# A change to a kernel

A Trainium2 kernel in raw Bass. Each change is traced through the code before it is run; then its result is given, and at the end why.

## The inputs

From the reference program:

~~~python
D_MODEL = 1024
BATCH = 1
SEQ = 256
DEPTH = 2
MEM_LEN = 256
MLA_HEADS = 8
MLA_NOPE_DIM = 64
MLA_ROPE_DIM = 32
MLA_V_DIM = 64
Q_LORA_RANK = 384
KV_LORA_RANK = 256
ROPE_THETA = 10000.0
DIL_HEADS = 8
DIL_HEAD_DIM = 64
DIL_PATTERNS = ((128, 1), (512, 4), (2048, 16))
N_BUCKETS = 32
MAX_DISTANCE = 2048
X_HEADS = 4
X_HEAD_DIM = D_MODEL // X_HEADS
D_FF = 4 * D_MODEL
Q_BLOCK = 128
EPS = 1e-6
MLA_WIDTH = MLA_HEADS * MLA_V_DIM
DIL_WIDTH = DIL_HEADS * DIL_HEAD_DIM
MIX_WIDTH = MLA_WIDTH + DIL_WIDTH
MLA_QK_DIM = MLA_NOPE_DIM + MLA_ROPE_DIM
IN_WIDTH = Q_LORA_RANK + KV_LORA_RANK + MLA_ROPE_DIM + 3 * DIL_WIDTH
DEPTH_2 = 1
D_MIX = D_MODEL
HEAD_DIM = 64
SG_WIDTH = D_MIX // 2
SG_GROUPS = SG_WIDTH // HEAD_DIM
SG_CHUNK = 128
NSA_WIDTH = D_MIX - SG_WIDTH
NSA_HEADS = NSA_WIDTH // HEAD_DIM
NSA_KV_HEADS = 2
NSA_GROUP = NSA_HEADS // NSA_KV_HEADS
KV_WIDTH = NSA_KV_HEADS * HEAD_DIM
N_BRANCH = 3
CMP_BLOCK = 32
CMP_STRIDE = 16
CMP_HIDDEN = 256
SLC_BLOCK = 64
def setup_inputs(seed=0):
    out = dict(first_inputs(seed))
    for name, value in second_inputs(seed + 1).items():
        if name != "x":
            out[name + "_2"] = value
    return out
def setup_inputs(seed=0):
    import zlib
    import numpy as np
    out = dict(_drawn_inputs(seed))
    spreads = {}
    factors = {'norm_mix_g_2': 2.695,
     'sg_ln_g_2': 8.0,
     'sg_ln_b_2': 8.0,
     'sg_b_2': 2.82,
     'q_norm_g_2': 8.0,
     'k_norm_g_2': 8.0,
     'cmp_b1_2': 8.0,
     'cmp_b2_2': 8.0,
     'mix_out_g_2': 3.217,
     'norm_mem_g_2': 8.0,
     'mem_kv_norm_g_2': 8.0,
     'mem_q_norm_g_2': 8.0,
     'mem_k_norm_g_2': 8.0,
     'norm_ffn_g_2': 7.173}
    for name, (base, spread) in spreads.items():
        noise = np.random.default_rng([zlib.crc32(name.encode()), seed]).standard_normal(out[name].shape)
        drawn = base * np.exp(spread * noise) if base else spread * noise
        out[name] = __import__('jax').numpy.asarray(drawn.astype(out[name].dtype))
    for name, factor in factors.items():
        out[name] = (out[name] * factor).astype(out[name].dtype)
    return out
~~~

## The kernel

This version passes the check below. Parts that the changes do not touch are left out, as marked.

~~~python
from contextlib import ExitStack
import numpy as np
import concourse.bass as bass
from concourse import mybir
F32 = mybir.dt.float32
F32R = mybir.dt.float32r
I32 = mybir.dt.int32
ALU = mybir.AluOpType
ACT = mybir.ActivationFunctionType
AX = mybir.AxisListType
P = 128
T = 256
TI = T // P
D = 1024
KD = D // P
EPS = 1e-6
DEPTH = 2
# ... lines 18 to 24 left out
HEADS = 8
# ... lines 26 to 33 left out
C_IDENT, C_SEL, C_BLOCK, C_CAUSAL = 0, 128, 256, 384
C_ONEHOT = 640
C_COL = 1152
C_CMP = 1160
C_PART = 1224
C_END = 1228
# ... lines 40 to 76 left out
N_MIX, N_MEM, N_KV, N_FFN, N_B1, N_MQ, N_MK, N_SGB, N_Q, N_K, N_B2, N_POS, N_ROWS = (
    0, 8, 16, 24, 32, 36, 37, 38, 46, 47, 50, 52, 84)
N_CMP = 15
# ... lines 80 to 91 left out
TE_ORDER = (
# ... lines 93 to 100 left out
    + [("slab", s) for s in range(20, 24)] + [("stat", 2), ("pair", 24), ("stat", 3), ("slab", 26),
     ("scores", 12), ("scores", 13), ("slab", 27), ("turn", 12), ("turn", 13), ("scores", 14), ("scores", 15),
     ("pv", 12), ("pv", 13), ("turn", 14), ("turn", 15),
     ("half", 28), ("pv", 14), ("pv", 15), ("half", 29), ("rest", 28), ("rest", 29), ("slab", 30), ("slab", 31),
     ("stat", 4), ("pair", 32), ("stat", 5)]
# ... lines 106 to 128 stand in the diff
    + [("out", 0)] + [("slab", s) for s in range(51, 55)] + [("out", 1)] + [("slab", s) for s in range(55, 59)]
# ... lines 130 to 157 left out
def bank_uses_2():
    uses = []
    for kind, n in TE_ORDER_2:
# ... lines 161 to 172 left out
        elif kind == "cpv":
# ... lines 174 to 181 stand in the diff
def o_bank_2(u):
    if u < 12:
# ... lines 184 to 190 stand in the diff
    "step", "y_evac", "cin", "cin_lo", "sgw_masked", "mem_inv", "hs_rstd", "hs_done", "ch_rows", "ch_evac", "ch_poly", "ch_g",
    "ch_lo", "kc_evac", "neg_rstd", "g_poly", "g_out", "ln_center", "ln_done", "vblk", "c_biased", "c_ready",
# ... lines 193 to 206 left out
    for first, name, signal, done in ((12, "xk", "xkv_evac", 1), (16, "xv", "xkv_evac", 5), (20, "mix", "a_evac", 1),
                                      (24, "xq", "z_evac", 17), (28, "xo", "a_evac", 5)):
# ... lines 209 to 216 left out
    for kind, n in TE_ORDER:
        if kind in ("slab", "half"):
# ... lines 219 to 252 left out
def build(nc, A, out):
    ctx = ExitStack()
    with ctx:
        def sem(name):
            return ctx.enter_context(nc.semaphore(name))
        def sb(name, shape, dt=F32, on=ctx):
            return on.enter_context(nc.sbuf_tensor(name, shape, dt))
# ... lines 260 to 267 left out
        cst = sb("cst", [P, C_END])
        toep = sb("toep", [P, HEADS, T])
        rope = sb("rope", [P, T])
# ... lines 271 to 279 left out
        root = sb("root", [P, 2 * T + 64])
# ... lines 281 to 283 left out
        row_inv = sb("row_inv", [P, 48])
        small = sb("small", [P, 16])
# ... lines 286 to 289 left out
        with early:
            q_t = sb("q_t", [P, HEADS, T], on=early)
            k_t = sb("k_t", [P, HEADS, T], on=early)
            v_mla = sb("v_mla", [P, TI, 512], on=early)
            v_dil = sb("v_dil", [P, TI, 512], on=early)
# ... lines 295 to 297 left out
            kx_t = sb("kx_t", [P, KD, T], on=early)
            vx = sb("vx", [P, TI, D], on=early)
            head_sq = sb("head_sq", [P, 2, 512], on=early)
# ... lines 301 to 305 left out
        sig = {name: sem(name) for name in PER}
# ... lines 307 to 321 left out
        once = {name: sem("b2_" + name) for name in ONCE}
        def value(name, layer, n):
            return layer * PER[name] + (n + (PER[name] if name in CREDIT else 0))
        ident = cst[:, C_IDENT:C_IDENT + P]
        sel = cst[:, C_SEL:C_SEL + P]
        ones = sb("ones", [P, P])
        causal = cst[:, C_CAUSAL:C_CAUSAL + T]
        eps = cst[:, C_COL + 4:C_COL + 5]
        def twice(ap):
            return ap.unsqueeze(1).broadcast_to([ap.shape[0], 2, T])
        def halves(bank):
            return bank.rearrange("p (a t) -> p a t", a=2)
# ... lines 334 to 416 left out
        def split_hi(act, layer, s):
            loads = s // RAW + 1 + (second(layer) and s >= 3)
            act.wait_ge(raw_loaded[s % RAW], layer * (16 * 32) + 16 * loads)
            if 64 * layer + s >= RING:
                act.wait_ge(sig["slab_used"], value("slab_used", layer, s - RING + 1))
            pieces = split_views_2 if second(layer) else split_views
            views = pieces(s if s < 64 else 0, w_hi[:, slot(layer, s)], raw[:, s % RAW])
            for n, (d, r) in enumerate(views):
                ins = act.activation(d, r, ACT.Copy)
            ins.then_inc(sig["slab_hi"], 1)
        def split_lo(dve, layer, s):
            dve.wait_ge(sig["slab_hi"], value("slab_hi", layer, s + 1))
            sp = s if s < 64 else 0
            pieces = split_views_2 if second(layer) else split_views
            for (d, r), (h, _) in zip(pieces(sp, w_lo[:, slot(layer, s)], raw[:, s % RAW]),
                                      pieces(sp, w_hi[:, slot(layer, s)], raw[:, s % RAW])):
                ins = dve.tensor_tensor(d, r, h.bitcast(F32), ALU.subtract)
            ins.then_inc(sig["slab_lo"], 1)
# ... lines 435 to 441 left out
        def bank(use, layer=0):
            return banks[(INDEX_2 if second(layer) else INDEX)[use] % N_BANKS]
# ... lines 444 to 543 left out
        def v2(name, n):
            return value(name, DEPTH, n)
# ... lines 546 to 552 left out
        ch_x, ch_y, ch_z = rope[:, 0:120], rope_q[:, 0:120], rope_k[:, 0:120]
        ln_rows = flat(toep)[:, 0:1024].rearrange("p (b n) -> p b n", b=2)
# ... lines 555 to 559 left out
        gates = rope[:, 128:176].rearrange("p (i h b) -> p i h b", i=TI, b=3)
        coef = rope[:, 176:224].rearrange("p (b i h) -> p b i h", b=3, i=TI)
        c_max, c_sum = rope_q[:, 128:144], rope_q[:, 144:160]
        ln_stat, mem_stat = rope_q[:, 176:182], rope_q[:, 182:186]
        ab_stat, neg_rstd = rope_q[:, 186:190], rope_q[:, 190:192]
        c_p = flat(qk_dil)[:, 0:512].rearrange("p (v a) -> p v a", v=2)
        c_pt = flat(qk_dil)[:, 512:1024].rearrange("p (v i t) -> p v i t", v=2, i=TI)
        c_z = flat(qk_dil)[:, 1024:1280].rearrange("p (v a) -> p v a", v=2)
# ... lines 568 to 573 stand in the diff
        block = ctx.enter_context(nc.Block())
        @block.sync
        def _(sp):
            for name in CREDIT:
                sp.sem_inc(sig[name], PER[name])
            sp.dma_start(ident, A["shape_constants"][:, C_IDENT:C_IDENT + P]).then_inc(i_load["ident"], 16)
            sp.dma_start(q_t[:, :, :].rearrange("p a b -> p (a b)").rearrange("p (i n) -> p i n", i=TI),
                         A["x"][0].rearrange("(i p) n -> p i n", p=P)).then_inc(i_load["x"], 16)
            sp.dma_start(k_t[:, :, :].rearrange("p a b -> p (a b)").rearrange("p (i n) -> p i n", i=TI),
                         A["mem"][0].rearrange("(i p) n -> p i n", p=P)).then_inc(i_load["mem"], 16)
# ... lines 584 to 681 left out
        def _(act):
# ... lines 683 to 732 left out
            def load_table(func):
                act.activation(small[:, 12:13], eps, func)
# ... lines 735 to 756 left out
            def causal_exps(layer, u):
                i, heads, kt = (unit_2 if second(layer) else unit)(u % 6)
                exps(layer, u, len(heads), P * kt, 16 * (u // 6) + 8 * i + heads[0], step=heads.step)
# ... lines 760 to 766 left out
            def turned_out(layer, u):
                act.wait_ge(sig["p_turned"], value("p_turned", layer, u + 1))
                if u >= PT_RING:
                    act.wait_ge(sig["pv"], value("pv", layer, u - PT_RING + 1))
                act.activation(p_t[:, u % PT_RING, :], bank(f"turn{u}", layer)[:, :], ACT.Copy)\
                    .then_inc(sig["pt_a"], 1)
# ... lines 773 to 915 left out
                split_hi(act, layer, 66)
# ... lines 917 to 927 stand in the diff
                act.wait_ge(once["ch_poly"], kind + 1)
                act.activation(ch_y[:, c], ch_z[:, c], ACT.Tanh, scale=GELU_B).then_inc(once["ch_tanh"], 1)
                act.wait_ge(once["ch_g"], kind + 1)
                act.activation(ch_hi[:, c], ch_z[:, c], ACT.Copy, scale=0.5).then_inc(once["ch_hi"], 1)
            def gelu_in(b):
                dst = (v_dil if b < 2 else vx)[:, :, 256 * (b % 2):256 * (b % 2) + 256]
                act.wait_ge(sig["slab_used"], v2("slab_used", 12 + b))
# ... lines 935 to 942 left out
            def gelu_tanh(b):
                act.wait_ge(once["g_poly"], b + 1)
                act.activation(gelu_part[b % 2], gelu_part[b % 2], ACT.Tanh, scale=GELU_B)\
                    .then_inc(once["g_tanh"], 1)
            def ab_squares(n):
                if n:
                    act.wait_ge(once["ab_var"], n)
                src = (a_tok if n < 2 else b_tok)[:, n % 2]
                act.activation(flat(rstd_c), src, ACT.Square, accum_out=ab_stat[:, n:n + 1])\
                    .then_inc(once["ab_var"], 1)
            def ab_root(n):
                act.wait_ge(once["ab_var"], 2 * n + 2)
                c = slice(2 * n, 2 * n + 2)
                act.activation(ab_stat[:, c], ab_stat[:, c], ACT.Sqrt, scale=1.0 / 512, bias=eps)\
                    .then_inc(once["ab_root"], 1)
            eps_64, eps_128, eps_4 = (cst[:, C_COL + c:C_COL + c + 1] for c in (5, 6, 7))
# ... lines 959 to 967 left out
            act.activation(mem_stat[:, 0:2], mem_stat[:, 0:2], ACT.Sqrt, scale=1.0 / D, bias=eps)\
                .then_inc(once["mem_root"], 1)
# ... lines 970 to 1021 stand in the diff
                    .then_inc(once["ln_var"], 1)
# ... lines 1023 to 1068 stand in the diff
                def ready(k):
# ... lines 1070 to 1077 left out
            root_of(DEPTH, 1, "stat1", T)
# ... lines 1079 to 1086 stand in the diff
            for u in (13, 15):
                turned_out(DEPTH, u)
# ... lines 1089 to 1108 left out
        def _(dve):
# ... lines 1110 to 1164 left out
            def bias_and_max(layer, u):
# ... lines 1166 to 1181 left out
            def turned_out(layer, u):
                dve.wait_ge(sig["p_turned"], value("p_turned", layer, u + 1))
                if u >= PT_RING:
                    dve.wait_ge(sig["pv"], value("pv", layer, u - PT_RING + 1))
                dve.tensor_copy(p_t[:, u % PT_RING, :], bank(f"turn{u}", layer)[:, :]).then_inc(sig["pt_v"], 1)
# ... lines 1187 to 1427 left out
            def then_next(ins):
# ... lines 1429 to 1439 stand in the diff
                        rr = rr.rearrange("p (a t) -> p a t", a=dst.shape[1])
                    ins = dve.scalar_tensor_tensor(dst, src, g_2[:, gain:gain + 1], rr, ALU.mult, ALU.mult)
                ins.then_inc(once["hs_done"], 1)
            def key_value(n):
                dve.wait_ge(sig["slab_used"], v2("slab_used", n + 2))
                b = bank(f"y{n + 1}", DEPTH)
                dve.tensor_tensor(k_t[:, n, :], b[:, 0:T], rstd[:, 0:T], ALU.mult)
                dve.tensor_tensor(v_mla[:, :, P * n:P * n + P], b[:, T:2 * T].rearrange("p (i c) -> p i c", i=TI),
                                  rstd[:, T:T + TI].unsqueeze(2).broadcast_to([P, TI, P]), ALU.mult)\
                    .then_inc(once["y_evac"], 1)
            def queries(n):
                dve.wait_ge(sig["slab_used"], v2("slab_used", n + 4))
                dve.tensor_tensor(q_t[:, 2 * n:2 * n + 2, :], halves(bank(f"y{n + 3}", DEPTH)[:, :]),
                                  twice(rstd[:, 0:T]), ALU.mult).then_inc(once["y_evac"], 1)
# ... lines 1454 to 1460 stand in the diff
                dve.tensor_tensor(x.rearrange("p (a n) -> p a n", a=2),
                                  bank(f"cht{kind}", DEPTH)[:, 0:60].rearrange("p (a n) -> p a n", a=2),
                                  g_2[:, N_B1 + 2 * kind:N_B1 + 2 * kind + 2].unsqueeze(2).broadcast_to([P, 2, 30]),
                                  ALU.add).then_inc(once["ch_evac"], 1)
                dve.wait_ge(once["ch_evac"], kind + 1)
# ... lines 1466 to 1471 stand in the diff
                dve.scalar_tensor_tensor(ch_lo[:, c], z, 0.5, ch_hi[:, c].bitcast(F32), ALU.mult, ALU.subtract)\
                    .then_inc(once["ch_lo"], 1)
            def gelu_poly(b):
                part = gelu_part[b % 2]
                x = (v_dil if b < 2 else vx)[:, :, 256 * (b % 2):256 * (b % 2) + 256]
                dve.wait_ge(once["g_square"], b + 1)
                then_next(dve.tensor_scalar(part, part, GELU_A, 1.0, ALU.mult, ALU.add))
                dve.tensor_tensor(part, part, x, ALU.mult).then_inc(once["g_poly"], 1)
            def gelu_out(b):
                x = (v_dil if b < 2 else vx)[:, :, 256 * (b % 2):256 * (b % 2) + 256]
                dve.wait_ge(once["g_tanh"], b + 1)
                dve.scalar_tensor_tensor(x, gelu_part[b % 2], 1.0, x, ALU.add, ALU.mult).then_inc(once["g_out"], 1)
            def per_head(ap):
                return ap.rearrange("p (h d) -> p h d", h=HEADS)
            def branch(i, o, weights, first):
                dst = b_tok[:, i] if first else o_tok[:, i, :]
                return dve.tensor_tensor(per_head(dst), per_head(o), weights.unsqueeze(2).broadcast_to([P, HEADS, 64]),
                                         ALU.mult)
            def attention_out(b):
# ... lines 1491 to 1501 left out
            def update(b, after, n, done, count):
                pair = x_t[:, 2 * b:2 * b + 2, :]
# ... lines 1504 to 1523 left out
            ins.then_inc(once["y_evac"], 1)
            dve.wait_ge(once["y_evac"], 1)
# ... lines 1526 to 1533 left out
            split_lo(dve, DEPTH, 4)
# ... lines 1535 to 1540 stand in the diff
            dve.tensor_tensor(cin_lo, cin, cin_hi.bitcast(F32), ALU.subtract).then_inc(once["cin_lo"], 1)
# ... lines 1542 to 1564 stand in the diff
                .then_inc(once["kc_evac"], 1)
            for v in range(2):
# ... lines 1567 to 1621 stand in the diff
                dve.tensor_tensor(c_p[:, v].rearrange("p (i j n) -> p i j n", i=TI, j=4),
                                  bank(f"cscores{v}", DEPTH)[:, 0:256].rearrange("p (i j n) -> p i j n", i=TI, j=4),
                                  cst[:, C_CMP:C_CMP + 64].rearrange("p (i n) -> p i n", i=TI).unsqueeze(2)
                                  .broadcast_to([P, TI, 4, 32]), ALU.add).then_inc(once["c_biased"], 1)
                dve.wait_ge(once["c_biased"], v + 1)
                then_next(dve.tensor_reduce(m, p3, AX.X, ALU.max, negate=True))
# ... lines 1628 to 1642 stand in the diff
            then_next(dve.tensor_scalar(c_sum, c_sum, 0.5, None, ALU.max))
            then_next(dve.reciprocal(c_sum, c_sum))
            for i in range(TI):
                ins = dve.tensor_tensor(coef[:, 0, i].rearrange("p (v j) -> p v j", v=2),
# ... lines 1647 to 1658 stand in the diff
                                  g_2[:, N_SGB:N_SGB + 8].unsqueeze(2).broadcast_to([P, 8, 64]), ALU.add)\
                    .then_inc(once["sgu_evac"], 1)
# ... lines 1661 to 1685 stand in the diff
                dve.wait_ge(once["ab_root"], n + 1)
                then_next(dve.reciprocal(ab_stat[:, c], ab_stat[:, c]))
                src = a_tok if n == 0 else b_tok
                for i in range(TI):
                    dve.scalar_tensor_tensor(src[:, i], src[:, i], ab_stat[:, 2 * n + i:2 * n + i + 1], out_gain[:, n],
# ... lines 1691 to 1701 stand in the diff
                update(b, "w", 0, "slab_used", 20 + b)
# ... lines 1703 to 1707 left out
            for n in range(2):
                dve.wait_ge(sig["slab_used"], v2("slab_used", 24 + n))
# ... lines 1710 to 1717 stand in the diff
                dve.tensor_reduce(neg_max[:, c:c + 2], halves(bank(f"scores{u}", DEPTH)[:, :]), AX.X, ALU.max,
# ... lines 1719 to 1746 left out
        def _(pe):
# ... lines 1748 to 1788 left out
            def stat(layer, n):
# ... lines 1790 to 1830 left out
            def scores(layer, u):
# ... lines 1832 to 1866 left out
            def pv(layer, u):
# ... lines 1868 to 1894 left out
            def slab(layer, s):
# ... lines 1896 to 1972 left out
            def pair(layer, s):
# ... lines 1974 to 1989 left out
            def stat_2(n):
# ... lines 1991 to 1994 left out
                    sum_tokens(DEPTH, b, n, False)
# ... lines 1996 to 2004 stand in the diff
                for m in range(2):
                    ins = pe.transpose(b[:, 30 * m:30 * m + 30], ch_rows[:, kind, P * m:P * m + P], ident[0:30, 0:30])
                ins.then_inc(once["ch_turned"], 1)
            def turn_token_weights(n):
# ... lines 2009 to 2012 left out
                ins.then_inc(once["sgw_turned"], 1)
            def turn_memory(n):
# ... lines 2015 to 2113 left out
            def slab_2(s):
# ... lines 2115 to 2178 left out
                elif s < 43:
                    wait = None
                    if s == 15:
                        def wait(k):
                            pe.wait_ge(sig["act_lo"], v2("act_lo", 8 + k + 1))
                    b = open_bank(pe, DEPTH, names[0])
                    if s == 19:
                        pe.wait_ge(sig["o_lo"], v2("o_lo", 4))
                    columns_slab(pe, DEPTH, s, b, *(o_parts if 19 <= s < 23 else act_parts), ready=wait)
                else:
                    n, c = divmod(s - 43, 4)
                    b = open_bank(pe, DEPTH, names[0]) if c == 0 else bank(f"down{n}", DEPTH)
                    if n == 0:
                        pe.wait_ge(sig["h_lo"], v2("h_lo", 4 * c + 4))
                    down_slab(DEPTH, s, b, c)
# ... lines 2194 to 2200 stand in the diff
            for kind, n in TE_ORDER_2:
# ... lines 2202 to 2220 left out
~~~

## The check

Each version is built for the chip and then run in the instruction-level simulator with its race detector on. The run must end, and the outputs must be finite and agree with the reference within bounds. A version can fail by a data race, a semaphore race, a deadlock, NaN or inf, wrong values, a read of memory that it has not written, or a refusal by the build. The simulator fills memory that was never written with NaN and refuses most reads of bytes that still belong to an earlier tile.

## Change 1, to the kernel above

~~~diff
--- before.py
+++ after.py
@@ -106,23 +106,20 @@
     + [("slab", s) for s in range(34, 64)] + [("stat", 6)])
 WARM = {("pair", 0): ("z0", 4), ("pair", 24): ("xq0", 3),
         ("pair", 32): ("up0", 3), }
-WARM_2 = {("pair", 0): ("y0", 4), ("hs", 1): ("hs1", 2), ("cht", 0): ("cht0", 3), ("slab", 9): ("gates", 10), ("slab", 10): ("kc", 4),
-          ("hs", 3): ("hs3", 3), ("slab", 11): ("g0", 2), ("pv", 1): ("g2", 3), ("scores", 8): ("scores8", 6),
-          ("mem", 2): ("mem2", 2), ("ot", 2): ("ot2", 10), ("slab", 19): ("w0", 2), ("hs", 6): ("hs6", 6),
-          ("scores", 12): ("scores12", 14), ("slab", 25): ("mo0", 2)}
+WARM_2 = {("pair", 0): ("y0", 4), ("ot", 2): ("ot2", 2), ("slab", 19): ("w0", 2), ("hs", 6): ("hs6", 6), ("hb", 6): ("hs6", 2),
+          ("scores", 12): ("scores12", 4), ("slab", 25): ("mo0", 2)}
 TE_ORDER_2 = (
-    [("pair", 0), ("stat", 0), ("slab", 2), ("slab", 3), ("slab", 4), ("hs", 0), ("sgw", 0), ("sgw", 1),
-     ("slab", 5), ("slab", 6), ("hs", 1), ("hs", 2), ("slab", 7), ("cht", 0), ("slab", 8), ("slab", 9), ("cht", 1),
-     ("slab", 10), ("hs", 3)]
-    + [("scores", u) for u in range(4)] + [("slab", 11), ("slab", 12), ("turn", 0), ("scores", 4), ("turn", 1),
-     ("pv", 0), ("scores", 5), ("turn", 2), ("pv", 1), ("slab", 13), ("turn", 3), ("pv", 2), ("turn", 4), ("pv", 3),
-     ("slab", 14), ("turn", 5), ("pv", 4), ("pv", 5)]
-    + [("vturn", 0), ("cscores", 0), ("cscores", 1)] + [("mem", b) for b in range(4)]
-    + [("scores", u) for u in range(6, 10)] + [("slab", 15), ("sgu", 0), ("sgu", 1), ("slab", 16), ("hs", 4), ("hs", 5),
-     ("cturn", 0), ("cpv", 0), ("cpv", 1), ("turn", 6), ("scores", 10), ("turn", 7), ("pv", 6), ("scores", 11),
-     ("turn", 8), ("pv", 7), ("slab", 17), ("turn", 9), ("pv", 8), ("turn", 10), ("pv", 9), ("turn", 11), ("pv", 10),
-     ("pv", 11), ("slab", 18)] + [("ot", b) for b in range(4)]
-    + [("slab", s) for s in range(19, 23)] + [("pair", 23), ("stat", 1), ("hs", 6), ("hs", 7)]
+    [("pair", 0), ("stat", 0), ("slab", 2), ("slab", 3), ("slab", 4), ("hs", 0), ("hs", 1), ("sgw", 0), ("sgw", 1),
+     ("slab", 5), ("hb", 0), ("hb", 1), ("hs", 2), ("slab", 6), ("hb", 2), ("cht", 0), ("slab", 7),
+     ("scores", 0), ("scores", 1), ("slab", 8), ("scores", 2), ("cht", 1), ("scores", 3), ("slab", 9), ("turn", 0), ("turn", 1),
+     ("slab", 10), ("scores", 4), ("pv", 0), ("scores", 5), ("pv", 1), ("turn", 2), ("turn", 3), ("slab", 11),
+     ("pv", 2), ("pv", 3), ("turn", 4), ("turn", 5), ("hs", 3), ("slab", 12), ("pv", 4), ("pv", 5), ("scores", 6),
+     ("scores", 7), ("vturn", 0), ("cscores", 0), ("slab", 13), ("cscores", 1), ("scores", 8), ("scores", 9), ("turn", 6)]
+    + [("mem", b) for b in range(4)] + [("slab", 14), ("scores", 10), ("turn", 7), ("pv", 6), ("pv", 7), ("cturn", 0),
+     ("slab", 15), ("cpv", 0), ("cpv", 1), ("scores", 11), ("turn", 8), ("turn", 9), ("slab", 16), ("hs", 4), ("pv", 8),
+     ("pv", 9), ("turn", 10), ("turn", 11), ("sgu", 0), ("sgu", 1), ("hb", 4), ("hs", 5), ("slab", 17), ("pv", 10),
+     ("pv", 11), ("hb", 5), ("slab", 18)] + [("ot", b) for b in range(4)]
+    + [("slab", s) for s in range(19, 23)] + [("pair", 23), ("stat", 1), ("hs", 6), ("hs", 7), ("hb", 6), ("hb", 7)]
     + [("scores", u) for u in range(12, 16)] + [("turn", 12), ("turn", 13), ("pv", 12), ("turn", 14), ("pv", 13),
      ("turn", 15), ("pv", 14), ("pv", 15)]
     + [("slab", 25), ("slab", 26), ("pair", 27), ("stat", 2)] + [("slab", s) for s in range(29, 51)]
@@ -174,8 +171,10 @@
             uses.append((f"oc{n}", "b_part", n + 1))
         elif kind == "mem":
             uses.append((f"mem{n}", "act_lo", 10 + 2 * n))
+        elif kind == "hb":
+            pass
         else:
-            signal = {"stat": "root", "sgw": "sgw_evac", "hs": "hs_root", "vturn": "vblk", "cht": "ch_evac",
+            signal = {"stat": "root", "sgw": "sgw_evac", "hs": "hs_done", "vturn": "vblk", "cht": "ch_evac",
                       "cscores": "c_biased", "sgu": "sgu_evac", "cturn": "cturn_evac", "ot": "o_lo", "out": "out_evac"}[kind]
             uses.append((f"{kind}{n}", signal, n + 1))
     return uses
@@ -184,7 +183,7 @@
         return o_bank(u)
     return 4 + (u - 12) // 2, u % 2 == 0, u % 2 == 1
 ONCE = [
-    "hs_mm", "ch_turned", "sgw_turned", "mem_turned", "vturned", "c_scores", "c_turned", "c_pv", "sgu_mm", "out_turned",
+    "hs_mm", "hs_spread", "ch_turned", "sgw_turned", "mem_turned", "vturned", "c_scores", "c_turned", "c_pv", "sgu_mm", "out_turned",
     "mem_scaled", "b_sum",
     "cin_hi", "mem_sum", "mem_root", "hs_square", "hs_root", "sgw_evac", "ch_tanh", "ch_hi", "gate_exp", "g_evac",
     "g_square", "g_tanh", "ln_var", "ln_root", "c_exp", "mv_evac", "ab_var", "ab_root", "out_evac",
@@ -568,6 +567,7 @@
         c_v = flat(qk_dil)[:, 1280:1792].rearrange("p (v a) -> p v a", v=2)
         kc = flat(qk_dil)[:, 1792:1856].rearrange("p (v n) -> p v n", v=2)
         kc_raw = flat(qk_dil)[:, 1856:1886]
+        head_inv = (small[:, 0:8], row_inv[:, 40:48])
         out_rows = flat(qk_dil).rearrange("p (b i n) -> p b i n", b=4, i=TI)
         prologue_x = flat(q_t).rearrange("p (i n) -> p i n", i=TI)
         prologue_mem = flat(k_t).rearrange("p (i n) -> p i n", i=TI)
@@ -917,11 +917,14 @@
             def head_square(n, src, dst, ready, count):
                 act.wait_ge(once[ready], count)
                 if n >= 2:
-                    act.wait_ge(once["hs_done"], n - 1)
+                    act.wait_ge(once["hs_spread"], {2: 1, 3: 2, 4: 3, 5: 2, 6: 4, 7: 5}[n])
+                if n == 5:
+                    act.wait_ge(once["hs_done"], 4)
                 act.activation(dst(head_sq[:, n % 2, :]), src, ACT.Square).then_inc(once["hs_square"], 1)
             def head_root(n, width, scale, bias):
                 act.wait_ge(once["hs_mm"], n + 1)
-                act.activation(head_sq[:, n % 2, 0:width], bank(f"hs{n}", DEPTH)[:, 0:width], ACT.Sqrt,
+                dst = head_sq[:, n % 2, 0:width] if n == 3 else head_inv[n % 2][:, 0:width]
+                act.activation(dst, bank(f"hs{n}", DEPTH)[:, 0:width], ACT.Sqrt,
                                scale=scale, bias=bias).then_inc(once["hs_root"], 1)
             def hidden_tanh(kind):
                 c = slice(60 * kind, 60 * kind + 60)
@@ -970,52 +973,62 @@
             act.wait_ge(once["cin"], 1)
             act.activation(cin_hi, cin, ACT.Copy).then_inc(once["cin_hi"], 1)
             head_square(0, k_t[:, 0:2, :], halves, "y_evac", 3)
+            head_square(1, q_t[:, 0:2, :], halves, "y_evac", 4)
             split_hi(act, DEPTH, 6)
-            head_root(0, 512, 1.0 / 64, eps)
-            split_hi(act, DEPTH, 7)
-            head_square(1, q_t[:, 0:2, :], halves, "y_evac", 4)
+            head_root(0, 8, 1.0 / 64, eps)
+            head_root(1, 8, 1.0, eps_64)
             head_square(2, q_t[:, 2:4, :], halves, "y_evac", 5)
             for n in range(2):
                 act.wait_ge(once["sgw_turned"], n + 1)
                 act.activation(sg_w[:, 4 * n:4 * n + 4], bank(f"sgw{n}", DEPTH)[:, :].rearrange(
                     "p (g t) -> p g t", g=4), ACT.Copy).then_inc(once["sgw_evac"], 1)
+            split_hi(act, DEPTH, 7)
+            head_root(2, 8, 1.0, eps_64)
+            load_table(ACT.Exp)
             split_hi(act, DEPTH, 8)
-            head_root(1, 512, 1.0, eps_64)
-            head_root(2, 512, 1.0, eps_64)
             split_hi(act, DEPTH, 9)
             hidden_tanh(0)
             split_hi(act, DEPTH, 10)
-            split_hi(act, DEPTH, 11)
-            hidden_tanh(1)
-            split_hi(act, DEPTH, 12)
-            head_square(3, kc_raw, lambda b: b[:, 0:30], "kc_evac", 1)
-            head_root(3, 30, 1.0 / 64, eps)
             causal_exps(DEPTH, 0)
             causal_exps(DEPTH, 1)
+            split_hi(act, DEPTH, 11)
+            causal_exps(DEPTH, 2)
+            hidden_tanh(1)
+            causal_exps(DEPTH, 3)
             act.wait_ge(sig["slab_used"], v2("slab_used", 10))
             act.wait_ge(once["neg_rstd"], 1)
             for i in range(TI):
                 ins = act.activation(gates[:, i], bank("gates", DEPTH)[:, 24 * i:24 * i + 24].rearrange(
                     "p (h b) -> p h b", b=3), ACT.Exp, scale=neg_rstd[:, i:i + 1])
             ins.then_inc(once["gate_exp"], 1)
+            turned_out(DEPTH, 1)
+            split_hi(act, DEPTH, 12)
+            causal_exps(DEPTH, 4)
             split_hi(act, DEPTH, 13)
-            causal_exps(DEPTH, 2)
-            causal_exps(DEPTH, 3)
+            turned_out(DEPTH, 3)
+            causal_exps(DEPTH, 5)
+            head_square(3, kc_raw, lambda b: b[:, 0:30], "kc_evac", 1)
+            gelu_in(0)
+            turned_out(DEPTH, 5)
+            gelu_tanh(0)
             split_hi(act, DEPTH, 14)
-            gelu_in(0)
-            causal_exps(DEPTH, 4)
-            turned_out(DEPTH, 1)
+            head_root(3, 30, 1.0 / 64, eps)
+            load_table(ACT.Exp)
+            gelu_in(1)
             split_hi(act, DEPTH, 15)
-            gelu_in(1)
-            causal_exps(DEPTH, 5)
-            gelu_tanh(0)
-            turned_out(DEPTH, 3)
             gelu_tanh(1)
+            causal_exps(DEPTH, 6)
+            causal_exps(DEPTH, 7)
+            def compressed_exp(v):
+                act.wait_ge(once["c_ready"], v + 1)
+                act.activation(c_p[:, v], c_p[:, v], ACT.Exp).then_inc(once["c_exp"], 1)
+            compressed_exp(0)
+            gelu_in(2)
             split_hi(act, DEPTH, 16)
-            turned_out(DEPTH, 5)
-            gelu_in(2)
-            split_hi(act, DEPTH, 17)
-            gelu_in(3)
+            gelu_tanh(2)
+            compressed_exp(1)
+            causal_exps(DEPTH, 8)
+            causal_exps(DEPTH, 9)
             act.wait_ge(once["ln_center"], 1)
             for i in range(TI):
                 act.activation(head_sq[:, i, :], v_dil[:, i, :], ACT.Square, accum_out=ln_stat[:, 2 + i:3 + i])\
@@ -1023,46 +1036,50 @@
             act.wait_ge(once["ln_var"], TI)
             act.activation(ln_stat[:, 2:4], ln_stat[:, 2:4], ACT.Sqrt, scale=1.0 / 512, bias=eps_4)\
                 .then_inc(once["ln_root"], 1)
-            gelu_tanh(2)
-            gelu_tanh(3)
-            for v in range(2):
-                act.wait_ge(once["c_ready"], v + 1)
-                act.activation(c_p[:, v], c_p[:, v], ACT.Exp).then_inc(once["c_exp"], 1)
+            load_table(ACT.Exp)
             act.wait_ge(sig["slab_used"], v2("slab_used", 15))
             for k in range(8):
                 act.wait_ge(once["mem_turned"], k // 2 + 1)
                 act.activation(act_hi[:, k], bank(f"mem{k // 2}", DEPTH)[:, T * (k % 2):T * (k % 2) + T], ACT.Copy,
                                scale=g_2[:, N_KV + k:N_KV + k + 1]).then_inc(sig["act_hi"], 1)
-            causal_exps(DEPTH, 6)
-            causal_exps(DEPTH, 7)
+            turned_out(DEPTH, 7)
+            gelu_in(3)
+            act.wait_ge(once["c_turned"], 1)
+            act.activation(c_pt.rearrange("p v i t -> p (v i t)"), bank("cturn0", DEPTH)[:, :], ACT.Copy)\
+                .then_inc(once["cturn_evac"], 1)
+            split_hi(act, DEPTH, 17)
+            causal_exps(DEPTH, 10)
+            gelu_tanh(3)
+            def memory_keys(n):
+                act.wait_ge(sig["slab_used"], v2("slab_used", 16 + n))
+                act.activation(kx_t[:, 2 * n:2 * n + 2, :], halves(bank(f"mk{n}", DEPTH)[:, :]), ACT.Copy)\
+                    .then_inc(once["mk_evac"], 1)
+                head_square(4 + n, kx_t[:, 2 * n:2 * n + 2, :], halves, "mk_evac", n + 1)
+            memory_keys(0)
             split_hi(act, DEPTH, 18)
-            causal_exps(DEPTH, 8)
-            causal_exps(DEPTH, 9)
-            head_square(4, kx_t[:, 0:2, :], halves, "mk_evac", 1)
-            head_square(5, kx_t[:, 2:4, :], halves, "mk_evac", 2)
+            turned_out(DEPTH, 9)
+            causal_exps(DEPTH, 11)
+            load_table(ACT.Sqrt)
+            memory_keys(1)
+            head_root(4, 4, 1.0 / P, eps)
             split_hi(act, DEPTH, 19)
-            head_root(4, 512, 1.0 / P, eps)
-            head_root(5, 512, 1.0 / P, eps)
-            turned_out(DEPTH, 7)
-            causal_exps(DEPTH, 10)
-            causal_exps(DEPTH, 11)
-            turned_out(DEPTH, 9)
-            split_hi(act, DEPTH, 20)
+            turned_out(DEPTH, 11)
+            act.wait_ge(once["sgu_out"], TI)
+            ab_squares(0)
+            ab_squares(1)
+            ab_root(0)
+            head_root(5, 4, 1.0 / P, eps)
             for n in range(2):
                 act.wait_ge(sig["slab_used"], v2("slab_used", 18 + n))
                 act.activation(mem_v[:, :, T * n:T * n + T], halves(bank(f"mv{n}", DEPTH)[:, :]), ACT.Copy)\
                     .then_inc(once["mv_evac"], 1)
                 if n == 0:
-                    turned_out(DEPTH, 11)
-                    act.wait_ge(once["sgu_out"], TI)
-                    ab_squares(0)
-                    ab_squares(1)
-                    ab_root(0)
+                    split_hi(act, DEPTH, 20)
+                    for i in range(TI):
+                        act.wait_ge(once["b_sum"], TI + i + 1)
+                        ab_squares(2 + i)
+                    ab_root(1)
             split_hi(act, DEPTH, 21)
-            for n in range(TI):
-                act.wait_ge(once["b_sum"], TI + n + 1)
-                ab_squares(2 + n)
-            ab_root(1)
             for b in range(4):
                 o_part(DEPTH, b, 4 * (b // 2), b % 2)
             def updated(after, splits):
@@ -1079,8 +1096,8 @@
             split_hi(act, DEPTH, 26)
             head_square(6, q_t[:, 0:2, :], halves, "mq_evac", 1)
             head_square(7, q_t[:, 2:4, :], halves, "mq_evac", 2)
-            head_root(6, 512, 1.0, eps_128)
-            head_root(7, 512, 1.0, eps_128)
+            head_root(6, 4, 1.0, eps_128)
+            head_root(7, 4, 1.0, eps_128)
             split_hi(act, DEPTH, 27)
             for u in range(12, 16):
                 exps(DEPTH, u, 2, T, 32 + 2 * (u - 12), halves(bank(f"scores{u}", DEPTH)[:, :]))
@@ -1429,11 +1446,24 @@
                 chain[0] += 1
                 ins.then_inc(once["step"], 1)
                 dve.wait_ge(once["step"], chain[0])
-            def head_norms(n, targets, width):
-                r = head_sq[:, n % 2, 0:width]
+            def head_inverse(n):
                 dve.wait_ge(once["hs_root"], n + 1)
-                dve.reciprocal(r, r).then_inc(once["hs_rstd"], 1)
-                dve.wait_ge(once["hs_rstd"], n + 1)
+                if n == 3:
+                    r = head_sq[:, n % 2, 0:30]
+                    dve.reciprocal(r, r).then_inc(once["hs_rstd"], 1)
+                    return
+                w = 8 if n < 4 else 4
+                r = head_inv[n % 2][:, 0:w]
+                then_next(dve.reciprocal(r, r))
+                dve.tensor_copy(head_sq[:, n % 2, :].rearrange("p (w c) -> p w c", w=w),
+                                r.unsqueeze(2).broadcast_to([P, w, 512 // w])).then_inc(once["hs_rstd"], 1)
+            def head_norms(n, targets):
+                if n == 3:
+                    r = head_sq[:, n % 2, 0:30]
+                    dve.wait_ge(once["hs_rstd"], n + 1)
+                else:
+                    r = bank(f"hs{n}", DEPTH)
+                    dve.wait_ge(once["hs_spread"], n + 1 - (n > 3))
                 for dst, src, gain, a, b in targets:
                     rr = r[:, a:b]
                     if len(dst.shape) == 3:
@@ -1454,7 +1484,7 @@
             def hidden_rows(kind):
                 dve.wait_ge(sig["slab_used"], v2("slab_used", 7 + 2 * kind))
                 dve.tensor_copy(ch_rows[:, kind], bank(f"ch{kind}", DEPTH)[0:30, 0:256]).then_inc(once["ch_rows"], 1)
-            def hidden(kind):
+            def hidden_poly(kind):
                 c = slice(60 * kind, 60 * kind + 60)
                 x, y, z = ch_x[:, c], ch_y[:, c], ch_z[:, c]
                 dve.wait_ge(once["ch_turned"], kind + 1)
@@ -1466,6 +1496,9 @@
                 then_next(dve.tensor_tensor(y, x, x, ALU.mult))
                 then_next(dve.tensor_scalar(y, y, GELU_A, 1.0, ALU.mult, ALU.add))
                 dve.tensor_tensor(z, y, x, ALU.mult).then_inc(once["ch_poly"], 1)
+            def hidden_out(kind):
+                c = slice(60 * kind, 60 * kind + 60)
+                x, y, z = ch_x[:, c], ch_y[:, c], ch_z[:, c]
                 dve.wait_ge(once["ch_tanh"], kind + 1)
                 dve.scalar_tensor_tensor(z, y, 1.0, x, ALU.add, ALU.mult).then_inc(once["ch_g"], 1)
                 dve.wait_ge(once["ch_hi"], kind + 1)
@@ -1535,6 +1568,7 @@
             key_value(0)
             key_value(1)
             split_lo(dve, DEPTH, 5)
+            queries(0)
             dve.wait_ge(once["mem_root"], 1)
             dve.reciprocal(mem_stat[:, 2:4], mem_stat[:, 0:2]).then_inc(once["mem_inv"], 1)
             dve.wait_ge(once["cin_hi"], 1)
@@ -1542,23 +1576,39 @@
             dve.wait_ge(once["sgw_loaded"], 16)
             dve.scalar_tensor_tensor(sg_w, causal[:, P:T].unsqueeze(1).broadcast_to([P, 8, P]), -1.0, sg_w,
                                      ALU.is_ge, ALU.mult).then_inc(once["sgw_masked"], 1)
+            split_lo(dve, DEPTH, 6)
+            queries(1)
+            head_inverse(0)
+            head_inverse(1)
             then_next(dve.memset(flat(qk_dil)[:, 1024:1856], 0.0))
-            split_lo(dve, DEPTH, 6)
-            queries(0)
-            head_norms(0, [(k_t[:, n, :], k_t[:, n, :], N_K + 1 + n, T * n, T * n + T) for n in range(2)], 512)
+            head_norms(0, [(k_t[:, n, :], k_t[:, n, :], N_K + 1 + n, T * n, T * n + T) for n in range(2)])
             split_lo(dve, DEPTH, 7)
-            queries(1)
+            head_norms(1, [(q_t[:, 0:2, :], q_t[:, 0:2, :], N_Q, 0, 512)])
+            head_inverse(2)
+            hidden_rows(0)
+            head_norms(2, [(q_t[:, 2:4, :], q_t[:, 2:4, :], N_Q, 0, 512)])
+            hidden_poly(0)
             split_lo(dve, DEPTH, 8)
-            hidden_rows(0)
-            for n in range(2):
-                head_norms(1 + n, [(q_t[:, 2 * n:2 * n + 2, :], q_t[:, 2 * n:2 * n + 2, :], N_Q, 0, 512)], 512)
+            hidden_out(0)
             split_lo(dve, DEPTH, 9)
-            hidden(0)
+            bias_and_max(DEPTH, 0)
+            bias_and_max(DEPTH, 1)
+            split_lo(dve, DEPTH, 10)
             hidden_rows(1)
-            split_lo(dve, DEPTH, 10)
+            bias_and_max(DEPTH, 2)
+            hidden_poly(1)
+            bias_and_max(DEPTH, 3)
+            hidden_out(1)
             split_lo(dve, DEPTH, 11)
-            hidden(1)
+            turned_out(DEPTH, 0)
+            flat_gates = rope[:, 128:176]
+            dve.wait_ge(once["gate_exp"], 1)
+            then_next(dve.tensor_scalar(flat_gates, flat_gates, 1.0, None, ALU.add))
+            then_next(dve.reciprocal(flat_gates, flat_gates))
+            bias_and_max(DEPTH, 4)
             split_lo(dve, DEPTH, 12)
+            bias_and_max(DEPTH, 5)
+            turned_out(DEPTH, 2)
             dve.wait_ge(sig["slab_used"], v2("slab_used", 11))
             kcb = bank("kc", DEPTH)
             dve.tensor_scalar(kc_raw, kcb[:, 0:30], g_2[:, N_B2:N_B2 + 1], None, ALU.add)\
@@ -1567,55 +1617,28 @@
                 dve.tensor_scalar(c_z[:, v].rearrange("p (a n) -> p a n", a=4)[:, :, 0:N_CMP],
                                   kcb[:, 64 + N_CMP * v:64 + N_CMP * v + N_CMP].unsqueeze(1).broadcast_to([P, 4, N_CMP]),
                                   g_2[:, N_B2 + 1:N_B2 + 2], None, ALU.add).then_inc(once["kc_evac"], 1)
-            head_norms(3, [(kc[:, :, 0:N_CMP], kc_raw.rearrange("p (v n) -> p v n", v=2), N_K, 0, 30)], 30)
-            for u in range(4):
-                bias_and_max(DEPTH, u)
+            attention_out(0)
             split_lo(dve, DEPTH, 13)
-            flat_gates = rope[:, 128:176]
-            dve.wait_ge(once["gate_exp"], 1)
-            then_next(dve.tensor_scalar(flat_gates, flat_gates, 1.0, None, ALU.add))
-            then_next(dve.reciprocal(flat_gates, flat_gates))
-            turned_out(DEPTH, 0)
-            split_lo(dve, DEPTH, 14)
-            bias_and_max(DEPTH, 4)
-            gelu_poly(0)
-            bias_and_max(DEPTH, 5)
-            turned_out(DEPTH, 2)
-            split_lo(dve, DEPTH, 15)
-            gelu_poly(1)
-            attention_out(0)
-            turned_out(DEPTH, 4)
-            gelu_out(0)
-            gelu_out(1)
-            split_lo(dve, DEPTH, 16)
             dve.wait_ge(once["ch_lo"], 2)
             back_inverse(DEPTH - 1, 2)
-            dve.wait_ge(once["g_out"], 2)
-            then_next(dve.tensor_reduce(ln_stat[:, 0:2], v_dil[:, :, :], AX.X, ALU.add))
-            then_next(dve.tensor_scalar(ln_stat[:, 0:2], ln_stat[:, 0:2], -1.0 / 512, None, ALU.mult))
-            dve.tensor_tensor(v_dil[:, :, :], v_dil[:, :, :], ln_stat[:, 0:2].unsqueeze(2).broadcast_to([P, TI, 512]),
-                              ALU.add).then_inc(once["ln_center"], 1)
+            gelu_poly(0)
+            turned_out(DEPTH, 4)
+            split_lo(dve, DEPTH, 14)
+            gelu_out(0)
+            head_inverse(3)
+            head_norms(3, [(kc[:, :, 0:N_CMP], kc_raw.rearrange("p (v n) -> p v n", v=2), N_K, 0, 30)])
+            gelu_poly(1)
             attention_out(1)
-            gelu_poly(2)
-            split_lo(dve, DEPTH, 17)
-            gelu_poly(3)
-            dve.wait_ge(once["ln_root"], 1)
-            then_next(dve.reciprocal(ln_stat[:, 4:6], ln_stat[:, 2:4]))
-            dve.wait_ge(once["ln_loaded"], 32)
-            for i in range(TI):
-                then_next(dve.scalar_tensor_tensor(v_dil[:, i, :], v_dil[:, i, :], ln_stat[:, 4 + i:5 + i],
-                                                   ln_rows[:, 0], ALU.mult, ALU.mult))
-            dve.tensor_tensor(v_dil[:, :, :], v_dil[:, :, :], ln_rows[:, 1].unsqueeze(1).broadcast_to([P, TI, 512]),
-                              ALU.add).then_inc(once["ln_done"], 1)
-            gelu_out(2)
-            gelu_out(3)
+            bias_and_max(DEPTH, 6)
+            bias_and_max(DEPTH, 7)
+            gelu_out(1)
             dve.wait_ge(once["vturned"], 1)
             for v in range(2):
                 ins = dve.tensor_tensor(c_v[:, v].rearrange("p (a d) -> p a d", a=4),
                                         bank("vturn0", DEPTH)[:, P * v:P * v + 64].unsqueeze(1).broadcast_to([P, 4, 64]),
                                         cst[:, C_PART:C_PART + 4].unsqueeze(2).broadcast_to([P, 4, 64]), ALU.mult)
             ins.then_inc(once["vblk"], 1)
-            for v in range(2):
+            def compressed_softmax(v):
                 p3 = c_p[:, v].rearrange("p (a n) -> p a n", n=32)
                 m = c_max[:, 8 * v:8 * v + 8]
                 dve.wait_ge(once["c_scores"], v + 1)
@@ -1628,15 +1651,34 @@
                 then_next(dve.tensor_scalar(m, m, 1.0e25, None, ALU.min))
                 dve.tensor_tensor(p3, p3, m.unsqueeze(2).broadcast_to([P, 8, 32]), ALU.add)\
                     .then_inc(once["c_ready"], 1)
+            compressed_softmax(0)
+            split_lo(dve, DEPTH, 15)
+            dve.wait_ge(once["g_out"], 2)
+            then_next(dve.tensor_reduce(ln_stat[:, 0:2], v_dil[:, :, :], AX.X, ALU.add))
+            then_next(dve.tensor_scalar(ln_stat[:, 0:2], ln_stat[:, 0:2], -1.0 / 512, None, ALU.mult))
+            dve.tensor_tensor(v_dil[:, :, :], v_dil[:, :, :], ln_stat[:, 0:2].unsqueeze(2).broadcast_to([P, TI, 512]),
+                              ALU.add).then_inc(once["ln_center"], 1)
+            gelu_poly(2)
+            compressed_softmax(1)
+            bias_and_max(DEPTH, 8)
+            bias_and_max(DEPTH, 9)
+            turned_out(DEPTH, 6)
+            gelu_out(2)
+            split_lo(dve, DEPTH, 16)
+            dve.wait_ge(once["ln_root"], 1)
+            then_next(dve.reciprocal(ln_stat[:, 4:6], ln_stat[:, 2:4]))
+            dve.wait_ge(once["ln_loaded"], 32)
+            for i in range(TI):
+                then_next(dve.scalar_tensor_tensor(v_dil[:, i, :], v_dil[:, i, :], ln_stat[:, 4 + i:5 + i],
+                                                   ln_rows[:, 0], ALU.mult, ALU.mult))
+            dve.tensor_tensor(v_dil[:, :, :], v_dil[:, :, :], ln_rows[:, 1].unsqueeze(1).broadcast_to([P, TI, 512]),
+                              ALU.add).then_inc(once["ln_done"], 1)
             for k in range(8):
                 dve.wait_ge(sig["act_hi"], v2("act_hi", 10 + k - k % 2))
                 dve.scalar_tensor_tensor(act_lo[:, k], bank(f"mem{k // 2}", DEPTH)[:, T * (k % 2):T * (k % 2) + T],
                                          g_2[:, N_KV + k:N_KV + k + 1], act_hi[:, k].bitcast(F32),
                                          ALU.mult, ALU.subtract).then_inc(sig["act_lo"], 1)
-            bias_and_max(DEPTH, 6)
-            bias_and_max(DEPTH, 7)
-            bias_and_max(DEPTH, 8)
-            bias_and_max(DEPTH, 9)
+            bias_and_max(DEPTH, 10)
             dve.wait_ge(once["c_exp"], 2)
             then_next(dve.tensor_reduce(c_sum, flat(qk_dil)[:, 0:512].rearrange("p (a n) -> p a n", n=32),
                                         AX.X, ALU.add))
@@ -1647,12 +1689,18 @@
                                         gates[:, i, :, 0].rearrange("p (v j) -> p v j", v=2),
                                         c_sum.rearrange("p (v i j) -> p v i j", v=2, i=TI)[:, :, i], ALU.mult)
             then_next(ins)
+            gelu_poly(3)
+            split_lo(dve, DEPTH, 17)
+            gelu_out(3)
+            for i in range(TI):
+                dve.wait_ge(once["c_pv"], i + 1)
+                branch(i, bank(f"oc{i}", DEPTH)[:, :], coef[:, 0, i], False).then_inc(once["b_part"], 1)
+            bias_and_max(DEPTH, 11)
+            turned_out(DEPTH, 8)
+            attention_out(2)
             split_lo(dve, DEPTH, 18)
-            def memory_keys(n):
-                dve.wait_ge(sig["slab_used"], v2("slab_used", 16 + n))
-                dve.tensor_copy(kx_t[:, 2 * n:2 * n + 2, :], halves(bank(f"mk{n}", DEPTH)[:, :]))\
-                    .then_inc(once["mk_evac"], 1)
-            memory_keys(0)
+            turned_out(DEPTH, 10)
+            head_inverse(4)
             for i in range(TI):
                 dve.wait_ge(once["sgu_mm"], i + 1)
                 dve.tensor_tensor(per_head(a_tok[:, i]), per_head(bank(f"sgu{i}", DEPTH)[:, :]),
@@ -1661,25 +1709,11 @@
                 dve.wait_ge(once["sgu_evac"], i + 1)
                 dve.scalar_tensor_tensor(a_tok[:, i], vx[:, i, 0:512], 0.5, a_tok[:, i], ALU.mult, ALU.mult)\
                     .then_inc(once["sgu_out"], 1)
-            memory_keys(1)
-            dve.wait_ge(once["c_turned"], 1)
-            dve.tensor_copy(c_pt.rearrange("p v i t -> p (v i t)"), bank("cturn0", DEPTH)[:, :])\
-                .then_inc(once["cturn_evac"], 1)
-            for i in range(TI):
-                dve.wait_ge(once["c_pv"], i + 1)
-                branch(i, bank(f"oc{i}", DEPTH)[:, :], coef[:, 0, i], False).then_inc(once["b_part"], 1)
-            turned_out(DEPTH, 6)
-            bias_and_max(DEPTH, 10)
-            bias_and_max(DEPTH, 11)
-            turned_out(DEPTH, 8)
-            split_lo(dve, DEPTH, 19)
-            attention_out(2)
             def memory_key_norms(n):
                 pair = kx_t[:, 2 * n:2 * n + 2, :]
-                head_norms(4 + n, [(pair, pair, N_MK, 0, 512)], 512)
+                head_norms(4 + n, [(pair, pair, N_MK, 0, 512)])
             memory_key_norms(0)
-            turned_out(DEPTH, 10)
-            split_lo(dve, DEPTH, 20)
+            split_lo(dve, DEPTH, 19)
             attention_out(3)
             def over_norms(n):
                 c = slice(2 * n, 2 * n + 2)
@@ -1691,11 +1725,13 @@
                                              ALU.mult, ALU.mult).then_inc(once["ab_scaled"], 1)
             dve.wait_ge(once["out_gain_loaded"], 16)
             over_norms(0)
+            head_inverse(5)
+            split_lo(dve, DEPTH, 20)
+            over_norms(1)
+            memory_key_norms(1)
             split_lo(dve, DEPTH, 21)
-            over_norms(1)
             for b in range(4):
                 o_rest(DEPTH, b, 4 * (b // 2), b % 2)
-            memory_key_norms(1)
             for b in range(4):
                 if b < 3:
                     split_lo(dve, DEPTH, 22 + b)
@@ -1710,8 +1746,10 @@
                 dve.tensor_tensor(q_t[:, 2 * n:2 * n + 2, :], halves(bank(f"mq{n}", DEPTH)[:, :]),
                                   twice(rstd[:, 0:T]), ALU.mult).then_inc(once["mq_evac"], 1)
             for n in range(2):
+                head_inverse(6 + n)
+            for n in range(2):
                 pair = q_t[:, 2 * n:2 * n + 2, :]
-                head_norms(6 + n, [(pair, pair, N_MQ, 0, 512)], 512)
+                head_norms(6 + n, [(pair, pair, N_MQ, 0, 512)])
             for u in range(12, 16):
                 dve.wait_ge(sig["scores"], v2("scores", u + 1))
                 c = 32 + 2 * (u - 12)
@@ -1996,9 +2034,21 @@
             def head_sums(n):
                 b = open_bank(pe, DEPTH, f"hs{n}")
                 pe.wait_ge(once["hs_square"], n + 1)
-                w = 30 if n == 3 else 512
-                over = cst[:, C_BLOCK:C_BLOCK + P] if n < 4 else ones[:, :]
-                pe.matmul(b[:, 0:w], over, head_sq[:, n % 2, 0:w], start=True, stop=True).then_inc(once["hs_mm"], 1)
+                if n == 3:
+                    pe.matmul(b[:, 0:30], cst[:, C_BLOCK:C_BLOCK + P], head_sq[:, n % 2, 0:30], start=True, stop=True)\
+                        .then_inc(once["hs_mm"], 1)
+                    return
+                over = cst[:, C_BLOCK:C_BLOCK + P:64] if n < 4 else ones[:, 0:1]
+                w = over.shape[1]
+                for j in range(4):
+                    ins = pe.matmul(b[:, w * j:w * j + w], head_sq[:, n % 2, P * j:P * j + P], over, start=True, stop=True)
+                ins.then_inc(once["hs_mm"], 1)
+            def head_spread(n):
+                b = bank(f"hs{n}", DEPTH)
+                pe.wait_ge(once["hs_rstd"], n + 1)
+                for j in range(4):
+                    ins = pe.matmul(b[:, P * j:P * j + P], head_sq[:, n % 2, P * j:P * j + P], ident, start=True, stop=True)
+                ins.then_inc(once["hs_spread"], 1)
             def turn_hidden(kind):
                 b = open_bank(pe, DEPTH, f"cht{kind}")
                 pe.wait_ge(once["ch_rows"], kind + 1)
@@ -2194,7 +2244,7 @@
             def pair_2(s):
                 names = [slab_banks_2(s + n)[0][0] for n in range(2)]
                 slab_pair(pe, DEPTH, s, names, {0: 0, 23: 16, 27: 24}[s])
-            steps_2 = {"slab": slab_2, "pair": pair_2, "stat": stat_2, "hs": head_sums, "sgw": turn_token_weights, "cht": turn_hidden, "mem": turn_memory,
+            steps_2 = {"slab": slab_2, "pair": pair_2, "stat": stat_2, "hs": head_sums, "hb": head_spread, "sgw": turn_token_weights, "cht": turn_hidden, "mem": turn_memory,
                        "vturn": turn_compressed_values, "cscores": compressed_scores, "cturn": turn_compressed,
                        "cpv": compressed_pv, "sgu": spatial, "scores": scores_2, "pv": pv_2, "ot": turn_o_2,
                        "turn": lambda u: turn(DEPTH, u), "out": turn_out}
~~~

### Trace

1. The hunks in order:
 - `WARM_2`/`TE_ORDER_2`: new PE order, new `hb` steps, and a new warm entry `("hb", 6): ("hs6", 2)`.
 - `bank_uses_2`: `hb` opens no bank, and an `hs` bank is released by `hs_done`.
 - `ONCE`: adds `hs_spread`.
 - `head_inv`: `small[:, 0:8]` and `row_inv[:, 40:48]`.
 - ACT: `head_square` waits and `head_root` targets change, the queue is reordered, and memory keys and `cturn0` evacuation move here.
 - DVE: `head_inverse` is new, `head_norms` reads PSUM, `hidden` is split in two, and the queue is reordered.
 - PE: `head_sums` puts tokens on partitions, and `head_spread` is added.

2. Shapes for n=0. `over = cst[:, C_BLOCK:C_BLOCK + P:64]` has two columns, so `w` is 2. For j=0..3 the stationary operand is `head_sq[:, 0, P*j:P*j+P]`, and the output is `b[:, 2j:2j+2]`, 8 columns in all. Column 2j+c at partition t is the sum over features for head half c. `head_root(0, 8, ...)` reads columns 0:8. The copy views `head_sq` as w=8, c=64, so column 64*(2j+c)+d holds r[t, 2j+c]. The spread against `ident` gives out[m, t] = r[t, 2j+m//64], which is the layout `head_norms` multiplies. For n=4, `ones[:, 0:1]` gives w=1, four columns and c=128. The last, n=7, matches n=4. The arithmetic closes.

3. Operand legality. Do four `start=True` matmuls in one bank spoil each other? The Trainium skill's PSUM page says `first_mm` clears bits, not data, and no column is accumulated later, so the four results stand. `head_norms` gives `scalar_tensor_tensor` one SBUF tensor, one PSUM tensor and a pointer scalar, within the limit of one PSUM tensor input on VectorE.

4. Semaphore counts. `hb` runs 0,1,2,4,5,6,7, so `hs_spread` reaches 1 to 7. The norm wait `n + 1 - (n > 3)` gives 1,2,3 and then 4,5,6,7. `hs_rstd` is raised by `head_inverse` in order 0..7, and `hb` n waits for n+1. `hs_done` reaches n+1 after norm n, the norms being queued 0..7. All counts agree.

5. Reuse of `head_sq`. Square 2 overwrites half 0 after spread 1. Square 3 overwrites half 1 after spread 2. Square 4 waits for 3 (`hb` 2). Square 5 waits for `hs_done` 4, because norm 3 reads half 1 directly. Squares 6 and 7 wait for spreads 4 and 5. The layer-norm squares also write both halves, after `ln_center`. DVE raises that after norms 2 and 3, and norm 2 has waited for spread 3. These close.

6. Reuse of `head_inv`. Root 2 rewrites `small[:, 0:8]` after `hs_mm` 3. PE reaches `hs` 2 after `hb` 0, which waited for the copy's `hs_rstd`. Root 5 rewrites `row_inv[:, 40:48]` long after `hb` 1. `causal_exps` indices stay below 32, and the last exps start at 32+2*3=38 and take two, ending at 40. The table dummy is `small[:, 12:13]`. Other users of `small` are left out.

7. Early deadlock search. ACT's `head_square(2)` waits for `hs_spread` 1 before the `sgw` evacuations. PE must reach `hb` 0 through `sgw` 0, `sgw` 1 and slab 5. DVE has queued `sgw_masked`, `split_lo` 5 and 6, `queries(1)` and both inverses before it needs spread 1. ACT's roots 0 and 1 precede square 2. No cycle shows here.

8. Middle. `head_square(3)` needs `kc_evac`, which needs slab 10, ahead of PE's `hs` 3. PE's turn 5 needs exps 5, ahead of square 3 on ACT. ACT waits for `slab_used` 15 before evacuating `mem`, and PE runs slab 14 immediately after the four mem turns. `cturn0` needs both compressed exps, which ACT has queued earlier. `RING`, `PT_RING` and `N_BANKS` are not printed, so exact ring waits stay open, but no cycle follows from printed lines.

9. Late. `hb` 5 needs `head_inverse(5)`, behind `attention_out(3)` on DVE. The last part, pv 11, precedes `hb` 5 on PE. `head_root(5)` follows `ab_root(0)`, whose `sgu_out` comes from DVE before that. `split_lo` 20 follows the inverse, and PE needs it only at slab 20. This closes.

10. Bank lifetime. Bank `hs6` is written by `head_sums(6)`, read by ACT's `head_root(6)`, rewritten by `head_spread(6)`, and read by norm 6. The second write waits on `hs_rstd` 7, which follows the DVE wait on `hs_root`, so `head_spread` itself is ordered after ACT's read.

11. Does the warm-up respect that lifetime? Earlier entries pair a step with the bank it, or a following step, is about to fill: `("hs", 6): ("hs6", 6)`, `("slab", 19): ("w0", 2)`, and the removed `("pv", 1): ("g2", 3)`, with slab 13 next. A warm-up after slab 19 would destroy `w0`, so it must run before its step, into a bank with no live contents. The loop at 2202 to 2220 that issues it is left out.

12. `("hb", 6): ("hs6", 2)` breaks that pattern. PE order is `hs` 6, `hs` 7, the two warm matmuls, then `hb` 6. The wait on `hs_rstd` 7 is inside `head_spread`, after the warm-up. The last printed PE wait before it is `hs_square` 8. ACT's queue is square 6, square 7, `head_root(6, 4, 1.0, eps_128)`, root 7. Thus `hs_square` 8 says only that square 7 finished, while root 6 reads `bank("hs6")[:, 0:4]` after it. Reopening `hs6` would wait only for its previous owner, already met at `hs` 6.

13. Consequence: two PE writes to `hs6` and ACT's read of `hs6` have no edge between them. Even with disjoint columns, the Trainium skill's PSUM page says a TensorE write and a ScalarE read of one bank and quadrant collide. The write also comes when the sums are live, so wrong roots could follow, but the unordered access is met first.

14. Weighing: layout, counts, buffer reuse and traced waits close. The one fault is the warm-up into the occupied `hs6` bank. It depends on the unprinted warm loop having no extra wait, which the shape of the other entries supports. The forecast is a data race between TensorE's warm matmuls and ScalarE's `head_root(6)`.

Verdict before the run: it fails with a data race (chance of passing: 42 in 100).

### Result

The version failed with a data race.

~~~text
PsumBankConflict: PSUM bank conflict (core 0): Activation READ(bank7) and the earlier PE WRITE(bank7) both use PSUM bank 7, partitions 0-31, and nothing orders them: the earlier instruction is PE instruction #8023 and engine Activation is only synchronized with PE instructions through #8017.
Prior Instruction I-13003 :  PE Matmult out=[dt.float32@bank7_set:[[512, 128], [1, 256]]] in=[dt.float32@cst_set:[[1228, 128], [1, 256]], dt.float32@cst_set:[[1228, 128], [1, 128]]] start_tensor_calc=True stop_tensor_calc=True tile_size=(128, 128) tile_position=(0, 0) 
Current Instruction I-1983 : ACT Activation wait:S[b2_hs_mm]>=7 out=[dt.float32@small_set:[[16, 128], [1, 4]]] in=[dt.float32@bank7_set:[[512, 128], [1, 4]], dt.float32@cst_set+1158:[[1228, 128], [1, 1]], 1, 0] func=ActivationFunctionType.Sqrt  update:S[b2_hs_root]++1
~~~

## Trying a fix

Steps 12 and 13 name it. PE #8023, reading two `cst` slices, is likely the second `hs6` warm matmul; Activation I-1983 is `head_root(6)`, synchronized only through #8017 by `b2_hs_mm` 7. The warm-up needs a bank without live sums: `scores12`, opened next.

~~~diff
--- before.py
+++ after.py
@@ -107,5 +107,5 @@
 WARM = {("pair", 0): ("z0", 4), ("pair", 24): ("xq0", 3),
         ("pair", 32): ("up0", 3), }
-WARM_2 = {("pair", 0): ("y0", 4), ("ot", 2): ("ot2", 2), ("slab", 19): ("w0", 2), ("hs", 6): ("hs6", 6), ("hb", 6): ("hs6", 2),
+WARM_2 = {("pair", 0): ("y0", 4), ("ot", 2): ("ot2", 2), ("slab", 19): ("w0", 2), ("hs", 6): ("hs6", 6), ("hb", 6): ("scores12", 2),
           ("scores", 12): ("scores12", 4), ("slab", 25): ("mo0", 2)}
 TE_ORDER_2 = (
~~~

Nothing then writes `hs6` between `head_sums(6)` and the spread, which waits on `hs_rstd` behind the root's read. Between `hb` 6 and `scores` 12 only `hb` 7 runs, in `hs7`, so `scores12` may be opened early, likely with a wait on its earlier owner; the existing `scores12` warm-up repeats that opening. The left-out warm loop, and a later fault in the final norms or the values, remain as risks, smaller than the evidence for the cure. Chance of passing: 84 in 100.

The patched version passed the check.

The pass confirms that moving the warm-up off `hs6` cures the fault; the patched version was not run on a chip. No order is added between the warm matmuls and root 6; they no longer use the same bank. Both warm matmuls stay at `hb` 6, now on `scores12`, so no part of the change is given up. What orders the early warm matmuls after the earlier owner of the `scores12` bank stands in left-out lines; the passing run shows only that no race was found there.

## Why change 1 failed

The deciding rule is the message's own: two engines on one PSUM bank and partition range need an order between them. A wait inside a step orders nothing that PE issues ahead of that step.

Before the change no `hb` step existed, and the `hs6` entry of `WARM_2` stood at `("hs", 6)`, ahead of the sums. That position protected the bank, and that entry stays in the patched version.

A chip could be harmed (not run): the Trainium skill's PSUM page reports an error and wrong reads on a collision of TensorE and ScalarE, and overwritten sums give wrong roots.

The trace in hindsight. The forecast before the run was right. Step 12 decided it: the warm-up sits before the wait on `hs_rstd`, and `hs_square` 8 does not cover root 6.

Step 6 is false in "Root 5 rewrites `row_inv[:, 40:48]`": `head_root(5, 4, ...)` writes `head_inv[1][:, 0:4]`, which is `row_inv[:, 40:44]`. The ordering it argues is unaffected. Step 3 is too wide where it gives `head_norms` one PSUM tensor: norm 3 reads `head_sq`, so its two tensor inputs are both in SBUF, and the limit holds there too.

Steps 11, 12 and 14 rested on the left-out warm loop and on `open_bank`. The failing run settles that no wait in them ordered the write against root 6. Step 8 left the ring waits open; the patched version ends in the simulator, which settles them for that run.

To carry over. When a filler matmul is placed ahead of a step's own waits, check that what PE has waited for by then orders the filler after the other engines' last accesses to what its bank and quadrants hold.
